# SSM input regrouping: the DRAM round trip through `sU` replaced by SBUF-to-SBUF DMAs on the ACT queue

A Trainium2 kernel in Tile, reviewed for correctness before it was run.

## The reference

~~~python
import math
import jax, jax.numpy as jnp
from jax import lax
import numpy as np
D_MODEL = 1024
BATCH = 1
SEQ = 512
DEPTH = 2
N_MIXERS = 2
N_HEADS = 16
HEAD_DIM = D_MODEL // N_HEADS
Q_BLOCK = 128
SSM_GROUP = 16
N_GROUPS = D_MODEL // SSM_GROUP
STATE = 64
D_FF = ((8 * D_MODEL // 3 + 127) // 128) * 128
CONV_W = 3
N_ATTN = (DEPTH + 1) // 2
N_SSM = DEPTH // 2
EPS = 1e-6
DT_MIN = 1e-3
DT_MAX = 1e-1
kernel_name = "hybrid_stickbreak_s5_convffn_adaln"
def rms_norm(x, g):
    xf = x.astype(jnp.float32)
    y = xf * lax.rsqrt(jnp.mean(xf * xf, axis=-1, keepdims=True) + EPS)
    return (y * g.astype(jnp.float32)).astype(x.dtype)
def modulate(h, shift, scale):
    return h * (1 + scale[:, None, :]) + shift[:, None, :]
def stick_breaking_attention(h, w_qkv, w_o):
    b, s, d = h.shape
    q, k, v = jnp.split(h @ w_qkv, 3, axis=-1)
    to_heads = lambda t: t.reshape(b, s, N_HEADS, HEAD_DIM).transpose(0, 2, 1, 3)
    q, k, v = to_heads(q), to_heads(k), to_heads(v)
    kf = k.astype(jnp.float32)
    vf = v.astype(jnp.float32)
    n_blk = s // Q_BLOCK
    qb = q.reshape(b, N_HEADS, n_blk, Q_BLOCK, HEAD_DIM).transpose(2, 0, 1, 3, 4)
    key_pos = jnp.arange(s)
    scale = HEAD_DIM ** -0.5
    def block(args):
        q_blk, blk_idx = args
        q_pos = blk_idx * Q_BLOCK + jnp.arange(Q_BLOCK)
        z = jnp.einsum('bhqd,bhkd->bhqk', q_blk.astype(jnp.float32), kf) * scale
        mask = key_pos[None, :] < q_pos[:, None]
        log_beta = jax.nn.log_sigmoid(z)
        log_1mb = jnp.where(mask, jax.nn.log_sigmoid(-z), 0.0)
        suffix = lax.cumsum(log_1mb, axis=3, reverse=True) - log_1mb
        w = jnp.where(mask, jnp.exp(log_beta + suffix), 0.0)
        o = jnp.einsum('bhqk,bhkd->bhqd', w, vf)
        return o.astype(h.dtype)
    o = lax.map(block, (qb, jnp.arange(n_blk)))
    o = o.transpose(1, 0, 3, 2, 4).reshape(b, s, d)
    return o @ w_o
def s5_ssm(h, w_in, a_re, a_im, log_dt, b_re, b_im, c_re, c_im, d_skip, w_glu, b_glu, w_o):
    b, s, d = h.shape
    u = h @ w_in
    uf = u.astype(jnp.float32)
    ug = uf.reshape(b, s, N_GROUPS, SSM_GROUP)
    lam = lax.complex(a_re.astype(jnp.float32), a_im.astype(jnp.float32))
    dt = jnp.exp(log_dt.astype(jnp.float32))[:, None]
    lam_bar = jnp.exp(lam * dt)
    b_mat = lax.complex(b_re.astype(jnp.float32), b_im.astype(jnp.float32))
    b_bar = ((lam_bar - 1) / lam)[..., None] * b_mat
    bu = jnp.einsum('gph,bsgh->bsgp', b_bar, ug.astype(jnp.complex64))
    a_seq = jnp.broadcast_to(lam_bar, (1, s, N_GROUPS, STATE))
    def combine(e1, e2):
        a1, x1 = e1
        a2, x2 = e2
        return a2 * a1, a2 * x1 + x2
    _, states = lax.associative_scan(combine, (a_seq, bu), axis=1)
    c_mat = lax.complex(c_re.astype(jnp.float32), c_im.astype(jnp.float32))
    y = jnp.einsum('ghp,bsgp->bsgh', c_mat, states).real.reshape(b, s, d)
    y = (y + d_skip.astype(jnp.float32) * uf).astype(h.dtype)
    z = jax.nn.gelu(y)
    g = z * jax.nn.sigmoid(z @ w_glu + b_glu)
    return g @ w_o
def conv_ffn(h, w_up, conv_w, conv_b, w_down):
    up = h @ w_up
    up = lax.conv_general_dilated(
        up, conv_w[:, None, :], window_strides=(1,), padding=[(CONV_W - 1, 0)],
        dimension_numbers=('NWC', 'WIO', 'NWC'), feature_group_count=2 * D_FF) + conv_b
    gate, val = jnp.split(up, 2, axis=-1)
    return (jax.nn.silu(gate) * val) @ w_down
def setup_inputs(seed: int = 0) -> dict:
    key = jax.random.key(seed)
    ks = iter(jax.random.split(key, 40))
    nrm = lambda shape, std: jax.random.normal(next(ks), shape, jnp.float32) * std
    D, G, P, H, F = D_MODEL, N_GROUPS, STATE, SSM_GROUP, D_FF
    n_idx = jnp.arange(P, dtype=jnp.float32)
    inp = {}
    inp["x"] = nrm((BATCH, SEQ, D), 1.0)
    inp["c"] = nrm((BATCH, D), 1.0)
    inp["norm_mix"] = 1.0 + nrm((DEPTH, D), 0.02)
    inp["norm_ffn"] = 1.0 + nrm((DEPTH, D), 0.02)
    inp["w_mod"] = nrm((DEPTH, D, 6 * D), 0.5 * D ** -0.5)
    inp["b_mod"] = nrm((DEPTH, 6 * D), 0.02)
    inp["w_qkv"] = nrm((N_ATTN, D, 3 * D), D ** -0.5)
    inp["w_o_attn"] = nrm((N_ATTN, D, D), D ** -0.5)
    inp["w_in_ssm"] = nrm((N_SSM, D, D), D ** -0.5)
    inp["a_re"] = -0.5 + nrm((N_SSM, G, P), 0.01)
    inp["a_im"] = math.pi * n_idx + nrm((N_SSM, G, P), 0.01)
    inp["log_dt"] = jax.random.uniform(next(ks), (N_SSM, G), jnp.float32,
                                       math.log(DT_MIN), math.log(DT_MAX))
    inp["b_re"] = nrm((N_SSM, G, P, H), (2 * H) ** -0.5)
    inp["b_im"] = nrm((N_SSM, G, P, H), (2 * H) ** -0.5)
    inp["c_re"] = nrm((N_SSM, G, H, P), (2 * P) ** -0.5 * 4.0)
    inp["c_im"] = nrm((N_SSM, G, H, P), (2 * P) ** -0.5 * 4.0)
    inp["d_skip"] = nrm((N_SSM, D), 1.0)
    inp["w_glu"] = nrm((N_SSM, D, D), D ** -0.5)
    inp["b_glu"] = nrm((N_SSM, D), 0.02)
    inp["w_o_ssm"] = nrm((N_SSM, D, D), D ** -0.5)
    inp["w_up"] = nrm((DEPTH, D, 2 * F), D ** -0.5)
    inp["conv_w"] = nrm((DEPTH, CONV_W, 2 * F), CONV_W ** -0.5)
    inp["conv_b"] = nrm((DEPTH, 2 * F), 0.02)
    inp["w_down"] = nrm((DEPTH, F, D), F ** -0.5)
    inp["norm_out"] = 1.0 + nrm((D,), 0.02)
    inp["w_fin"] = nrm((D, 2 * D), 0.5 * D ** -0.5)
    inp["b_fin"] = nrm((2 * D,), 0.02)
    return inp
def reference(x, c, norm_mix, norm_ffn, w_mod, b_mod, w_qkv, w_o_attn, w_in_ssm,
              a_re, a_im, log_dt, b_re, b_im, c_re, c_im, d_skip, w_glu, b_glu, w_o_ssm,
              w_up, conv_w, conv_b, w_down, norm_out, w_fin, b_fin):
    c_act = jax.nn.silu(c)
    for i in range(DEPTH):
        mod = c_act @ w_mod[i] + b_mod[i]
        sh1, sc1, g1, sh2, sc2, g2 = jnp.split(mod, 6, axis=-1)
        h = modulate(rms_norm(x, norm_mix[i]), sh1, sc1)
        j = i // N_MIXERS
        if i % N_MIXERS == 0:
            y = stick_breaking_attention(h, w_qkv[j], w_o_attn[j])
        else:
            y = s5_ssm(h, w_in_ssm[j], a_re[j], a_im[j], log_dt[j], b_re[j], b_im[j],
                       c_re[j], c_im[j], d_skip[j], w_glu[j], b_glu[j], w_o_ssm[j])
        x = x + g1[:, None, :] * y
        h = modulate(rms_norm(x, norm_ffn[i]), sh2, sc2)
        x = x + g2[:, None, :] * conv_ffn(h, w_up[i], conv_w[i], conv_b[i], w_down[i])
    fin = c_act @ w_fin + b_fin
    sh, sc = jnp.split(fin, 2, axis=-1)
    return modulate(rms_norm(x, norm_out), sh, sc)
_drawn_inputs = setup_inputs
def setup_inputs(seed=0):
    import zlib
    import numpy as np
    out = dict(_drawn_inputs(seed))
    spreads = {}
    factors = {'norm_mix': 8.0,
     'norm_ffn': 7.087,
     'a_re': 64.0,
     'b_im': 2.688,
     'c_im': 2.677,
     'b_glu': 64.0,
     'conv_b': 7.45,
     'norm_out': 8.333,
     'b_re': 2.978,
     'c_re': 2.949,
     'b_fin': 2.902}
    for name, (base, spread) in spreads.items():
        noise = np.random.default_rng([zlib.crc32(name.encode()), seed]).standard_normal(out[name].shape)
        drawn = base * np.exp(spread * noise) if base else spread * noise
        out[name] = __import__('jax').numpy.asarray(drawn.astype(out[name].dtype))
    for name, factor in factors.items():
        out[name] = (out[name] * factor).astype(out[name].dtype)
    return out
~~~

## The kernel before

This version passed the check below.

Parts that the change does not touch are left out, as marked.

~~~python
import math
from contextlib import ExitStack, contextmanager
import concourse.bass as bass
import concourse.tile as tile
from concourse import mybir
F32 = mybir.dt.float32
F32R = mybir.dt.float32r
BF16 = mybir.dt.bfloat16
I32 = mybir.dt.int32
AF = mybir.ActivationFunctionType
ALU = mybir.AluOpType
PSUM = bass.MemoryType.PSUM
DRAM = bass.MemoryType.DRAM
P = 128
T = 512
D = 1024
KD = D // P
F = 2816
NF = F // P
NH = 16
HD = 64
NG = 64
NPAIR = NG // 2
GROUPS = (8, 8, 6)
CH = 8
NC = T // CH
EPS = 1e-6
NW = 5
MIDK = 1
STATK = 0
HEADK = 6
HEADS = (1, 2)
HEADB = (3, 2)
HEADW = (4, 8, 11, 13)
UPRE = 12
NACC = 6
NIDLE = (7, 4, 4)
USTG = (6, 7)
BGU = 2
PACE = 12.0
NHOLD = 2
APIN = 7
FILL = (4, 7, 10, 14)
FILL0 = (8, 10, 12, 14)
FILL7 = (6, 9, 12, 15)
TST = (0, 2, 3)
FINK = 5
FINV = 1
FINA = 8
FINS = 8
FINT = 1
FINL = 1
FORD = (0, 1, 2, 3, 4, 5, 6, 7)
FINC = 512
NGLU = 5
NU = 4
NPRE = 3
KPRE = 5
NWT = 4
MIDN = 2
TAIL = 3
DUP = 's'
QK = 'kq'
BGA = 5
ZM = ((1, 0), (1, 1), (3, 0), (3, 1))
OMB = 9
TAUX = 7
_COLS = [("c0", KD), ("norm_mix", 2 * KD), ("norm_ffn", 2 * KD), ("b_mod", 96), ("norm_out", KD),
         ("b_fin", 16), ("b_glu", KD), ("conv_w", 2 * 3 * 2 * NF), ("conv_b", 2 * 2 * NF),
         ("d_skip", KD), ("log_dt", NPAIR), ("a_re", NPAIR), ("a_im", NPAIR)]
_OFF = {}
# ... lines 72 to 75 left out
NSMALL = _n
NMOD = _OFF["conv_w"]
OUT_SHAPE = (2, D * T // 2)
# ... lines 79 to 81 left out
def _trunk(ctx, tc, I, out, tap):
    nc = tc.nc
    V, S, G, PE, SP = nc.vector, nc.scalar, nc.gpsimd, nc.tensor, nc.sync
    def pool(name, bufs=1, **kw):
        return ctx.enter_context(tc.tile_pool(name=name, bufs=bufs, **kw))
# ... lines 87 to 94 left out
    def bank(p=None, name="ps"):
        p = p or mm
        return p.tile([P, 512], F32, tag="b", name=name)
    x = [xp.tile([P, T], F32, tag=f"x{k}", name=f"x{k}") for k in range(KD)]
    small = cp.tile([P, NSMALL], F32, tag="small", name="small")
    consts = cp.tile([P, 272], F32, tag="consts", name="consts")
    gctx = ExitStack()
    gvp = gctx.enter_context(tc.tile_pool(name="gemv", bufs=1, side="right"))
    cact = gvp.tile([P, D], F32, tag="cact", name="cact")
    crow = wp.tile([P, D], F32, tag="wraw", bufs=3, name="crow")[0:1, :]
    SP.dma_start(crow, I["c"])
    for k in range(KD):
        SP.dma_start(x[k], I["xT"][k * P:(k + 1) * P, :])
    ident = consts[:, 0:128]
    maskf = consts[:, 128:256]
    delta = consts[:, 256:272]
    ones = cp.tile([P, P], F32, tag="ones", name="ones")
    V.memset(ones, 1.0)
    epst = cp.tile([P, 1], F32, tag="epst", name="epst")
    V.memset(epst, EPS)
    maskb = cp.tile([P, T], BF16, tag="maskb", name="maskb")
    def sm(name, i=0, n=KD):
        o = _OFF[name] + i
        return small[:, o:o + n]
    pin = {"head": []}
    line = {}
    def follow(eng, fn):
# ... lines 122 to 124 left out
    def load_w(src, n=D, name="w", own=None, lined=False):
        raw = wp.tile([P, D], F32, tag="wraw", bufs=3, name=name + "_r")
        if isinstance(own, list):
            pin["load"] = SP.dma_start(raw, src)
            cols = slice(0, D // 2), slice(D // 2, D)
            for q, cs in enumerate(cols):
# ... lines 131 to 134 left out
        if own:
            wh, wl = (own.tile([P, D], F32R, tag=name + g, name=name + g) for g in ("_h", "_l"))
        else:
            wh = wp.tile([P, D], F32R, tag="wH", bufs=NW, name=name + "_h")
            wl = wp.tile([P, D], F32R, tag="wL", bufs=NW, name=name + "_l")
        pin["load"] = SP.dma_start(raw[:, :n], src)
        order = follow if lined else lambda eng, fn: fn()
        order("S", lambda: S.activation(wh[:, :n], raw[:, :n], AF.Copy))
        pin["split"] = order("V", lambda: V.tensor_tensor(wl[:, :n], raw[:, :n], wh[:, :n].bitcast(F32), ALU.subtract))
        return wh, wl
    def mm3(ps, lhs, rhs, start, stop, pinned=False):
# ... lines 146 to 151 left out
    def head_w(srcs, nm):
        hx = ExitStack()
        own = hx.enter_context(tc.tile_pool(name=f"hw{nm}", bufs=1, side="right", reuse_waits="tile"))
# ... lines 155 to 159 left out
    raw = cp.tile([P, 112], F32, tag="modraw", name="modraw")
    mod = cp.tile([P, 112], F32, tag="mod", name="mod")
    G.memset(raw, 0.0)
    def gemv_step(col, pinned=True, w=None, load=True, lined=False):
        if w is None:
            w = gvp.tile([P, D], F32, tag="wg", bufs=2, name=f"wg{col}")
        if load:
            SP.dma_start(w, I["w_modT"][col * P:(col + 1) * P, :])
        mul = lambda: V.scalar_tensor_tensor(w, w, 1.0, cact, ALU.mult, ALU.mult, accum_out=raw[:, col:col + 1])
        ins = follow("V", mul) if lined else mul()
# ... lines 170 to 191 left out
    def scale_of(name, l, base):
        a = cp.tile([P, KD], F32, tag=f"A{name}{l}", name=f"A{name}{l}")
        V.scalar_tensor_tensor(a, mod[:, base:base + KD], 1.0, sm(name, l * KD), ALU.add, ALU.mult)
        return a
    HALF = (slice(0, T // 2), slice(T // 2, T))
    FULL = slice(0, T)
    def new_acc():
        return np_.tile([P, T], F32, tag="acc", bufs=1, name="acc")
    def acc_sq(acc, k, cr=FULL):
        if k == 0:
            S.activation(acc[:, cr], x[0][:, cr], AF.Square)
        else:
            sq = np_.tile([P, T], F32, tag="sq", bufs=2, name="sq")
            S.activation(sq[:, cr], x[k][:, cr], AF.Square)
            V.tensor_tensor(acc[:, cr], acc[:, cr], sq[:, cr], ALU.add)
    def rstd_new(acc):
        return dict(acc=acc, ps=bank(aux, "stat"), dg=np_.tile([P, T], F32, tag="dg", bufs=1, name="dg"), bc={})
    def pe_pin(ins):
        tc.keep_in_program_order(ins)
    def sqrt_table():
        warm = np_.tile([P, 64], F32, tag="warm", bufs=1, name="warm")[:, 0:1]
        tc.keep_in_program_order(S.activation(warm, ones[:, 0:1], AF.Sqrt))
    def rstd_y(R, cr, pinned=False, more=(), between=lambda: None):
# ... lines 215 to 224 left out
        v, sd, y, t = (np_.tile([P, 4], F32, tag=g, bufs=2, name=g)[:, :t1 - t0] for g in ("nv", "nsd", "ny", "ntm"))
# ... lines 226 to 245 left out
    def new_h():
        hh = [hp_.tile([P, T], F32R, tag=f"hH{k}", name=f"hH{k}") for k in range(KD)]
        hl = [hp_.tile([P, T], F32R, tag=f"hL{k}", name=f"hL{k}") for k in range(KD)]
        return hh, hl
    def half_cols(ap, cr):
        return ap.rearrange("p (j c) -> p j c", j=CH)[:, :, cr.start // CH:cr.stop // CH]
    def norm_tile(h, k, bc, a, b, cr=FULL, pinned=False, first=None, mid=None):
        n = cr.stop - cr.start
        t = np_.tile([P, T], F32, tag="nt1", bufs=2, name="nt1")[:, :n]
        u = np_.tile([P, T], F32, tag="nt2", bufs=1, name="nt2")[:, :n]
        for part in HALF if cr == FULL and isinstance(bc, dict) else (cr,):
            src = bc[part.start] if isinstance(bc, dict) else bc
            pin["nt"] = V.tensor_tensor(t[:, part.start - cr.start:part.stop - cr.start], x[k][:, part], src[:, part], ALU.mult)
        hh, hl = h[0][k][:, cr], h[1][k][:, cr]
        hf = hh.bitcast(F32)
        keep = pe_pin if pinned else lambda ins: None
        keep(pin["nt"])
        if first:
            first()
# ... lines 265 to 271 left out
        keep(dve)
        pin["head"].append([act, aff, dve])
    def head_mm(R, h, a, b, hd):
        pin["head"] = []
        todo = [(k, HALF[0]) for k in range(HEADK)] + [(k, HALF[1]) for k in range(HEADK)] + [(k, FULL) for k in range(HEADK, KD)]
        made = 0
# ... lines 278 to 288 left out
    def behind_head(pins=None):
        with ExitStack() as st:
            for ins in pin["head"][-1] if pins is None else pins:
                st.enter_context(tc.issue_after(ins.ins))
            yield
    def resid(mt, ps, gate, cr, acc2, perm, lined=False):
        xs, pv = x[mt][:, cr], ps[:, cr]
        if perm:
            xs = xs.rearrange("p (c j) -> p j c", j=CH)
            pv = half_cols(ps, cr)
        add = lambda: V.scalar_tensor_tensor(xs, pv, gate, xs, ALU.mult, ALU.add)
# ... lines 300 to 302 left out
    def out_proj(wsrc, rhs, gcol, acc2, nm, tail=TAIL, perm=False, n=D, after=lambda: None, part=(), last=None, head=None, getw=None, step=lambda: None, early={}):
# ... lines 304 to 335 left out
        if head:
            pin["hw"] = head_w(*head)
        sqrt_table()
        R = rstd_new(acc2)
# ... lines 340 to 359 left out
    def ffn(l, R, prep=None, last=None, hook=lambda: None):
# ... lines 361 to 364 left out
        with ExitStack() as fc:
            fp = fc.enter_context(tc.tile_pool(name=f"ffn{l}", bufs=1, reuse_waits="tile"))
# ... lines 367 to 381 left out
            def conv(i, s, ps):
                mt = s * NF + i
                ca = fp.tile([P, T], F32, tag=f"ca{s}", bufs=2, name=f"ca{s}")
# ... lines 385 to 391 left out
            def unit_out(i, j, pss, nxt=lambda: None):
# ... lines 393 to 396 left out
                m = fp.tile([P, T], F32, tag="gm", bufs=1, name="gm")
                follow("V", lambda: V.tensor_tensor(m, cg, cv, ALU.mult))
                nxt()
                gh = fp.tile([P, T], F32R, tag=f"gH{j}", name=f"gH{i}")
                gl = fp.tile([P, T], F32R, tag=f"gL{j}", name=f"gL{i}")
# ... lines 402 to 413 left out
            for gi, gn in enumerate(GROUPS):
# ... lines 415 to 418 left out
                if gi == 0:
                    hx, ws = pin["hw"]
                    hd = [(q, s, ws[2 * q + s], bank(name=f"up{l}_{q}_{s}")) for q in range(2) for s in range(2)]
                    head_mm(R, h, a, b, [q[2:] for q in hd])
                    hx.close()
                    for q in range(4):
                        with behind_head(pin["head"][HEADW[q]]):
                            split_next(False)
                    pin["prep"] = [pin["split"]]
                    for q in range(2):
                        gs.append(unit_out(q, q, [hd[2 * q + s][3] for s in range(2)]))
# ... lines 430 to 458 left out
    def attention(acc, late):
        with ExitStack() as av_, ExitStack() as ac:
            vp = av_.enter_context(tc.tile_pool(name="attnv", bufs=1, reuse_waits="tile"))
            otile = lambda i, nm: vp.tile([P, T], F32, tag=f"o{i}", name=nm)
            wgs = vp.tile([P, 4, D], F32, tag="vn", name="wgs")
            def wload(v, k):
                c = mcol(0, v, k)
                pe_pin(SP.dma_start(wgs[:, (2 * k + 1 - v) % 4, :], I["w_modT"][c * P:(c + 1) * P, :]))
            wload(1, 0)
            SP.dma_start(consts, I["consts"])
            SP.dma_start(small[:, :NMOD], I["small"][:, :NMOD])
            wload(0, 0)
            a = cp.tile([P, KD], F32, tag="Amix0", name="Amix0")
            def loads(k):
                for v in (1, 0):
                    wload(v, k)
                raw = wp.tile([P, D], F32, tag="wraw", bufs=3, name=f"wv{k}_r")
                pin["load"] = SP.dma_start(raw, I["w_v"][k * P:(k + 1) * P, :])
                pe_pin(pin["load"])
                return raw
            def high(k):
                w = [wp.tile([P, D], F32R, tag=f"w{g.upper()}", bufs=NW, name=f"wv{k}_{g}") for g in "hl"]
# ... lines 481 to 496 left out
            R = rstd_new(acc)
            R["bc"] = {0: bank(aux, "rbc"), T // 2: bank(name="rbc")}
            rb = np_.tile([P, T], F32, tag="sq", bufs=2, name="rb")
# ... lines 500 to 512 left out
            raw0 = wp.tile([P, D], F32, tag="wraw", bufs=3, name="wv0_r")
            pe_pin(SP.dma_start(raw0, I["w_v"][0:P, :]))
            wv0 = [wp.tile([P, D], F32R, tag=f"w{g.upper()}", bufs=NW, name=f"wv0_{g}") for g in "hl"]
            def high0(q):
# ... lines 517 to 530 left out
            raws = {1: loads(1)}
            SP.dma_start(small[:, NMOD:], I["small"][:, NMOD:])
            raws[2] = loads(2)
            for q, cr in enumerate(HALF):
# ... lines 535 to 540 left out
            for k in range(1, KD):
# ... lines 542 to 553 left out
                w = nxt[0]
            last_load = pin["load"]
            G.memset(maskb[:, :T - P], 0.0)
            G.tensor_scalar(maskb[:, T - P:], maskf, -1.0, 1.0, ALU.mult, ALU.add)
            vn = vp.tile([P, 4, D], F32, tag="vn", name="vn")
# ... lines 559 to 566 left out
            warm = np_.tile([P, 64], F32, tag="warm", bufs=1, name="warm")[:, 0:1]
            pe_pin(S.activation(warm, ones[:, 0:1], AF.Sigmoid))
            ap = ac.enter_context(tc.tile_pool(name="attn", bufs=1, reuse_waits="tile"))
            kz = [[ap.tile([P, T], F32R, tag=f"kz{b}{h2}", name=f"kz{b}{h2}") for h2 in range(2)] for b in range(2)]
# ... lines 571 to 573 left out
            with behind_head([last_load]):
                SP.dma_start(sV[0:1, :].rearrange("o (a b) -> (o a) b", a=16), kz[0][0][HD:HD + 16, :D // 16].bitcast(F32))
            vs = [otile(i, f"vs{i}") for i in range(8)]
            for i in range(8):
                nb, tt = divmod(i, 4)
                SP.dma_start(sV[1 + tt * P:1 + (tt + 1) * P, nb * 512:(nb + 1) * 512], vn[:, tt, nb * 512:(nb + 1) * 512])
            for i in range(8):
                nb, tt = divmod(i, 4)
                SP.dma_start(vs[i], sV[tt * P:(tt + 1) * P, nb * 512:(nb + 1) * 512])
            for i in range(8):
                nb, tt = divmod(i, 4)
# ... lines 585 to 590 left out
            def proj(pr):
                units, r = [], [None, None]
                qk[pr] = r
                def unit(s, w, ps, k):
# ... lines 595 to 598 left out
                    if s:
                        kl = kz[pr % 2]
                        st = [ap.tile([P, T], F32R, tag=g, bufs=2, name=f"{g}{pr}") for g in ("kA", "kB")]
                    else:
                        st = [np_.tile([P, T], F32, tag=g, bufs=2, name=f"q_{g}{pr}").bitcast(F32R) for g in ("sq", "nt1")]
                    for h2, (t, own, other) in enumerate(((st[0], lo, hi), (st[1], hi, lo))):
                        S.activation(t[own], ps[own], AF.Copy)
                        if s:
                            if DUP == "d":
                                SP.dma_start(t[other], t[own])
                            elif DUP == "s":
                                S.activation(t[other], ps[own], AF.Copy)
# ... lines 611 to 622 left out
            def z_row(pr, i):
# ... lines 624 to 635 left out
                for h2 in range(2):
                    om = ap.tile([P, T], F32, tag="om", bufs=OMB, name="om")
                    S.activation(om[:, :n], zs[h2][:, :n], AF.Sigmoid, scale=-scale)
                    pin["scan"] = V.tensor_tensor_scan(om[:, :n][:, ::-1], om[:, :n][:, ::-1], maskb[:, T - n:][:, ::-1], 1.0, ALU.mult, ALU.max)
                    wts[pr][h2][i] = om
            wT = {}
            def t_grp(pr, gi):
                js = ((0,), (1,), (2, 3))[gi]
                for h2 in range(2):
# ... lines 645 to 652 left out
                    t = ap.tile([P, T], F32, tag="wT", bufs=NWT, name="wT")
# ... lines 654 to 724 left out
            window(7, wo_units(range(KPRE), range(3)), FILL7)
            with behind_head([pin["scan"]]):
                bg(4, False)
            early = {mt: load_w(wsrc(mt), name=f"wo{mt}") for mt in (3, 4)}
# ... lines 729 to 733 left out
            R = out_proj(wsrc, list(zip(oh, ol)), mcol(0, 2, 0), acc2, "wo", part=[(w, ps, 7) for w, ps in part], early=early,
                         head=([up_src(0, q, s) for q in range(2) for s in range(2)], "upo"))
        return R
    sB = dram.tile([8, P, 2, 512], F32, tag="sB", name="sB")
    sC = dram.tile([8, P, 8, P], F32, tag="sC", name="sC")
    sT = dram.tile([8, P, 8, P], F32, tag="sT", name="sT")
    sR = dram.tile([8, P, 2, 256], F32, tag="sR", name="sR")
    sL = dram.tile([2, 8, NPAIR * P], F32, tag="sL", name="sL")
    decay = cp.tile([P, NPAIR], F32, tag="decay", name="decay")
    def ssm_prep(fc):
        pp = fc.enter_context(tc.tile_pool(name="prep", bufs=1, reuse_waits="tile"))
        E = G
# ... lines 746 to 754 left out
        def gen():
            pw = pp.tile([P, 2, 9, NPAIR], F32, tag="pw", name="pw")
            npi = pp.tile([P, 9, NPAIR], F32, tag="npi", name="npi")
            fr, fi = (pp.tile([P, NPAIR], F32, tag=g, name=g) for g in ("fr", "fi"))
            tc1 = ExitStack()
            pt_ = tc1.enter_context(tc.tile_pool(name="prept", bufs=1, reuse_waits="tile"))
            def v32(tag, n=NPAIR, dt=F32):
                return pt_.tile([P, n], dt, tag=tag, name=tag)
            def expo(dst, src):
                xx, k, r, p = (v32(f"e{q}") for q in range(4))
                ki = v32("eki", dt=I32)
                MAGIC = 12582912.0
# ... lines 767 to 785 left out
            NA = 9
            an, k, co, si = (pt_.tile([P, NA, NPAIR], F32, tag=g, name=g) for g in ("an", "sk", "co", "si"))
            for q in range(NA):
                V.tensor_scalar(an[:, q, :], ph, float(1 << q), None, ALU.mult)
            MAGIC = 12582912.0
# ... lines 791 to 807 left out
            tmp, tmp2 = (pt_.tile([P, 3, NPAIR], F32, tag=g, name=g) for g in ("c1", "c2"))
# ... lines 809 to 828 left out
            lf = pt_.tile([P, 2, 8, NPAIR], F32, tag="lf", name="lf")
            lt1, lt2 = (pt_.tile([P, 8, NPAIR], F32, tag=g, name=g) for g in ("lt1", "lt2"))
# ... lines 831 to 833 left out
            def lf_out():
# ... lines 835 to 837 left out
                lt = pt_.tile([P, 4, P], F32, tag="lt", name="lt")
                S.activation(lt.rearrange("p m n -> p (m n)"), pt, AF.Copy)
                SP.dma_start(sL.rearrange("r (s a) (q n) -> (a q) (r s) n", s=2, n=P), lt)
            HP = NPAIR // 2
            for hb in range(2):
                ps_ = slice(hb * HP, (hb + 1) * HP)
                tb = pt_.tile([P, 2, HP, NC], F32, tag="tb", name="tb")
                tt = pt_.tile([P, 2, HP, 32], F32, tag="tt", name="tt")
# ... lines 846 to 859 left out
            pb = tc2.enter_context(tc.tile_pool(name="prepb", bufs=1, reuse_waits="tile"))
            kza = pb.tile([P, 2, 112 + P], F32, tag="kz", name="kz")
            bda = pb.tile([P, 2, 2, 4, 32], F32, tag="bd", name="bd")
            E.memset(kza[:, :, :112], 0.0)
            E.memset(bda, 0.0)
            t1 = pb.tile([P, 4 * 144], F32, tag="t1", name="t1")
            t2 = pb.tile([P, 4 * 144], F32, tag="t2", name="t2")
            bb = pb.tile([P, 2, NPAIR, 16], F32, tag="bb", name="bb")
            ball = pb.tile([P, 2, NPAIR, 16], F32, tag="bl", name="ball")
            for ri in range(2):
                SP.dma_start(ball[:, ri].rearrange("p a b -> p (a b)"), I[("b_re", "b_im")[ri]])
            def v3(t):
                return t[:, :512].rearrange("p (q o) -> p q o", o=16)
            cmul(bb[:, 0], bb[:, 1], ball[:, 0], ball[:, 1], bcast(fr, 16), bcast(fi, 16), v3(t1), v3(t2))
            def direct(bi, bd, cl):
# ... lines 875 to 881 left out
                for j in range(8):
                    SP.dma_start(sT[bi].rearrange("(h j) g c -> j g h c", j=8)[j], kz[:, 112 - 16 * j:240 - 16 * j])
            def held(out, in_):
                tc.keep_in_program_order(SP.dma_start(out, in_))
            def load_bl(bi):
                lam = pb.tile([P, 2, 512], F32, tag="lam", name="lam")
                bt = pb.tile([P, 2, 512], F32, tag="bt", name="bt")
# ... lines 889 to 893 left out
            def cl_out(bi, cl):
                for ri in range(2):
                    for g2 in range(2):
                        held(sC[bi, ri * 64:ri * 64 + 64].rearrange("n (q g) c -> g n q c", g=2)[g2],
                             cl[g2 * 64:g2 * 64 + 64, ri, :, 1:, :].rearrange("n q a h -> n q (a h)"))
            owe = None
            nxt = load_bl(0)
            for bi in range(8):
                qs = slice(bi * 4, bi * 4 + 4)
                if owe:
                    cl_out(bi - 1, owe[2])
                bc = pb.tile([P, 2, 4, 16], F32, tag="bc", name="bc")
                for ri in range(2):
                    held(bc[:, ri].rearrange("p a b -> p (a b)"), I[("c_re", "c_im")[ri]][:, bi * 64:(bi + 1) * 64])
                bl = pb.tile([P, 2, 512], F32, tag="bl", name="bl")
                lam, bt = nxt
                cmul(bl[:, 0], bl[:, 1], lam[:, 0], lam[:, 1], bt[:, 0], bt[:, 1], t1[:, :512], t2[:, :512])
                yield
                held(sB[bi].rearrange("p r n -> p (r n)"), bl.rearrange("p r n -> p (r n)"))
                if bi < 7:
                    nxt = load_bl(bi + 1)
                if owe:
                    direct(*owe)
                cl = pb.tile([P, 2, 4, 9, 16], F32, tag="cl", name="cl")
                def v4(t):
                    return t[:, :4 * 144].rearrange("p (q a h) -> p q a h", q=4, a=9)
                def cpv(ap):
                    v = ap[:, :, qs].rearrange("p a q -> p q a")
                    return v.rearrange("p q (a o) -> p q a o", o=1).to_broadcast([P, 4, 9, 16])
                def cv(ri):
                    return bc[:, ri].rearrange("p q (o h) -> p q o h", o=1).to_broadcast([P, 4, 9, 16])
                E.tensor_tensor(v4(t1), cv(0), cpv(pw[:, 0]), ALU.mult)
                E.tensor_tensor(v4(t2), cv(1), cpv(npi), ALU.mult)
                E.tensor_tensor(cl[:, 0], v4(t1), v4(t2), ALU.add)
                E.tensor_tensor(v4(t1), cv(0), cpv(npi), ALU.mult)
                E.tensor_tensor(v4(t2), cv(1), cpv(pw[:, 0]), ALU.mult)
                E.tensor_tensor(cl[:, 1], v4(t1), v4(t2), ALU.subtract)
                bd = bda[:, bi % 2]
                for g2 in range(2):
                    rr = slice(g2 * 64, g2 * 64 + 64)
                    E.tensor_copy(bd[rr, :, :, g2 * 16:g2 * 16 + 16], bb[rr, :, qs, :])
                owe = bi, bd, cl
                yield
            cl_out(7, owe[2])
            direct(*owe)
            tc2.close()
        g = gen()
        def step():
            try:
                with behind_head(), behind_head(pin["prep"]):
                    next(g)
                return True
            except StopIteration:
                return False
        return step
    sU = dram.tile([8, CH, P, NC], F32, tag="sU", name="sU")
    sV = dram.tile([T + 1, D], F32, tag="sV", name="sV")
    def ssm(R):
        b = mod[:, mcol(1, 0, 0):mcol(1, 0, 0) + KD]
        a = scale_of("norm_mix", 1, mcol(1, 1, 0))
        h = new_h()
        with ExitStack() as zc:
            zp = zc.enter_context(tc.tile_pool(name="ssz", bufs=1, reuse_waits="tile"))
            zf = [zp.tile([P, T], F32, tag=f"z{k}", name=f"z{k}") for k in range(KD)]
            blk = [dict() for _ in range(8)]
            with ExitStack() as sc:
                tp = sc.enter_context(tc.tile_pool(name="sst", bufs=1, reuse_waits="tile"))
                def load_scan(bi):
                    d = blk[bi]
                    d["B"] = tp.tile([P, 2, 512], F32, tag="pB", bufs=2, name="pB")
                    d["R"] = tp.tile([P, 2, 256], F32, tag="pR", bufs=2, name="pR")
                    for g, src in (("B", sB), ("R", sR)):
                        follow("P", lambda: SP.dma_start(d[g].rearrange("p r n -> p (r n)"), src[bi].rearrange("p r n -> p (r n)")))
                def load_out(bi):
                    d = blk[bi]
                    d["T"] = tp.tile([P, 8, P], F32, tag="pT", bufs=2, name="pT")
                    d["C"] = tp.tile([P, 8, P], F32, tag="pC", bufs=2, name="pC")
                    for g, src in (("T", sT), ("C", sC)):
                        follow("P", lambda: SP.dma_start(d[g].rearrange("p r n -> p (r n)"), src[bi].rearrange("p r n -> p (r n)")))
                for bi in range(2):
                    load_scan(bi)
                for bi in range(2):
                    load_out(bi)
                hx, ws = pin["hw"]
                hd = [(ws[bi], bank(name=f"u{bi}")) for bi in range(4)]
                head_mm(R, h, a, b, hd)
                hx.close()
                sp = sc.enter_context(tc.tile_pool(name="ssm", bufs=1, reuse_waits="tile"))
                dense = []
                def run(n):
                    for q in range(min(n, len(dense))):
                        dense.pop(0)()
                def mm(*q, **kw):
                    pe_pin(PE.matmul(*q, **kw))
                def u_out(bi, ps):
                    d = blk[bi]
                    ut = sp.tile([P, CH, NC], F32, tag="ut", bufs=2, name="ut")
                    S.activation(ut, ps.rearrange("p (c j) -> p j c", j=CH), AF.Copy)
                    S.dma_start(sU[bi].rearrange("j p c -> p j c"), ut)
                    u = d["u"] = sp.tile([P, 8, NC], F32, tag="u", bufs=NU, name="u")
                    pin["u"] = SP.dma_start(u.rearrange("p g c -> p (g c)"), sU[bi].rearrange("j (h g) c -> h j (g c)", g=8))
                for bi in range(4):
                    u_out(bi, hd[bi][1])
                u_loads = pin["u"]
                bg(2)
                rhos = [sp.tile([P, 4, NC], F32, tag=f"rho{q}", name=f"rho{q}") for q in range(2)]
                sts = [sp.tile([P, 8, NC], F32, tag=f"st{q}", name=f"st{q}") for q in range(2)]
                for q in range(2):
                    V.memset(rhos[q][:, :, 0:1], 0.0)
                    V.memset(sts[q][:, :, 0:1], 0.0)
                def st_scan(bi):
                    d = blk[bi]
                    u = d["u"]
                    rho = rhos[bi % 2]
                    S.activation(rho[:, :, 1:], decay[:, bi * 4:bi * 4 + 4].rearrange("p (q o) -> p q o", o=1).to_broadcast([P, 4, NC - 1]), AF.Copy)
                    pv = bank(aux, name=f"pv{bi}")
                    for q in range(4):
                        for ri in range(2):
                            for g2 in range(2):
                                mm(pv[g2 * 64:g2 * 64 + 64, ri * 256 + q * 64:ri * 256 + q * 64 + 64],
                                   d["B"][:, ri, q * P + g2 * 64:q * P + g2 * 64 + 64], u[:, 2 * q + g2, :], start=True, stop=True)
                    R = d["R"]
                    v2 = pv.rearrange("p (r n) -> p r n", r=2)
                    cosb, sinb = (R[:, q:q + 1, :].to_broadcast([P, 2, 256]) for q in range(2))
                    rho = rho.rearrange("p q c -> p (q c)")
                    def tmp(tag, bufs=1):
                        return sp.tile([P, 2, 256], F32, tag=tag, bufs=bufs, name=tag)
                    m1, m2, vr = tmp("m1", 2), tmp("m2"), tmp("vr")
                    V.tensor_tensor(m1, v2, cosb, ALU.mult)
                    V.tensor_tensor(m2, v2[:, ::-1, :], sinb, ALU.mult)
                    for ri in range(2):
                        V.tensor_tensor(m1[:, ri], m1[:, ri], m2[:, ri], (ALU.add, ALU.subtract)[ri])
                        V.tensor_tensor_scan(vr[:, ri], rho, m1[:, ri], 0.0, ALU.mult, ALU.add)
                    s1, s2 = tmp("m1", 2), tmp("m2")
                    V.tensor_tensor(s1, vr, cosb, ALU.mult)
                    V.tensor_tensor(s2, vr[:, ::-1, :], sinb, ALU.mult)
                    for ri in range(2):
                        pin["comb"] = V.tensor_tensor(s1[:, ri], s1[:, ri], s2[:, ri], (ALU.subtract, ALU.add)[ri])
                    st = d["st"] = sts[bi % 2]
                    for ri in range(2):
                        for g2 in range(2):
                            S.activation(st[ri * 64:ri * 64 + 64].rearrange("p (q g) c -> p q g c", g=2)[:, :, g2, 1:],
                                         s1[g2 * 64:g2 * 64 + 64, ri].rearrange("p (q c) -> p q c", q=4)[:, :, :NC - 1], AF.Copy)
                def st_out(bi):
                    d = blk[bi]
                    u, st = d["u"], d["st"]
                    py = bank(aux, name=f"py{bi}")
                    for src, tab in ((u, "T"), (st, "C")):
                        for q in range(4):
                            for g2 in range(2):
                                mm(py[g2 * 64:g2 * 64 + 64, q * P:(q + 1) * P], src[:, 2 * q + g2, :], d[tab][:, 2 * q + g2, :],
                                   start=tab == "T" and q == 0, stop=tab == "C" and q == 3)
                    yn = d["yn"] = sp.tile([P, 8, 4, 16], F32, tag="yn", bufs=2, name="yn")
                    S.activation(yn.rearrange("p i q h -> p q i h"), py.rearrange("p (q i h) -> p q i h", q=4, i=8), AF.Copy)
                def st_tr(bi):
                    yn = blk[bi]["yn"]
                    for i in range(4):
                        pe_pin(PE.transpose(pz[:, i * P:(i + 1) * P], yn[:, 2 * i:2 * i + 2].rearrange("p i q h -> p (i q h)"), ident))
                    for i in range(2):
                        for g2 in range(2):
                            S.activation(zf[bi][g2 * 64:g2 * 64 + 64].rearrange("p (a i c) -> p a i c", a=4, i=2)[:, :, i, :],
                                         pz[i * 64:i * 64 + 64].rearrange("p (a g c) -> p a g c", a=4, g=2)[:, :, g2, :], AF.Gelu_apprx_tanh)
                    tap(f"z{bi}", zf[bi])
                def u_units(bi):
                    with behind_head(pin["head"][HEADW[bi - 4]]):
                        w = load_w(I["w_in"][bi * P:(bi + 1) * P, :], name=f"win{bi}")
                    ps = bank(name=f"u{bi}")
                    def unit(k):
                        mm3(ps, wk(w, k), (h[0][k], h[1][k]), k == 0, k == KD - 1, True)
                        if k == KD - 1:
                            u_out(bi, ps)
                    dense.extend(lambda k=k: unit(k) for k in range(KD))
                def glu_units(k):
                    with behind_head([u_loads]):
                        w = load_w(I["w_gluk"][k * P:(k + 1) * P, :], n=NGLU * P, name=f"wglk{k}")
                    S.activation(zh[0][k], zf[k], AF.Copy)
                    V.tensor_tensor(zh[1][k], zf[k], zh[0][k].bitcast(F32), ALU.subtract)
                    dense.extend(lambda mt=mt: mm3(gb[mt], wk(w, mt), (zh[0][k], zh[1][k]), k == 0, k == KD - 1, True) for mt in range(NGLU))
                def glu_w(mt):
                    return load_w(I["w_glu"][(mt - NGLU) * P:(mt - NGLU + 1) * P, :], name=f"wgl{mt}")
                u_units(4)
                u_units(5)
                run(UPRE)
                st_scan(0)
                load_scan(2)
                u_units(6)
                run(USTG[0])
                st_scan(1)
                u_units(7)
                run(USTG[1])
                pz = bank(name="pz")
                gb = None
                for s_ in range(2, 10):
                    st_out(s_ - 2)
                    if s_ < 8:
                        st_scan(s_)
                    if s_ + 1 < 8:
                        load_scan(s_ + 1)
                    if s_ < 8:
# ... lines 1093 to 1100 left out
                    if s_ >= 8:
                        with behind_head([pin["comb"]]):
                            bg(4, False)
                    run(100)
# ... lines 1105 to 1111 left out
            gp = zc.enter_context(tc.tile_pool(name="ssg", bufs=1, reuse_waits="tile"))
            gz = []
            for mt in range(KD):
# ... lines 1115 to 1121 left out
                sg = gp.tile([P, T], F32, tag="sg", bufs=2, name="sgl")
                S.activation(sg, ps, AF.Sigmoid, bias=sm("b_glu", mt, 1))
                V.tensor_tensor(sg, sg, zf[mt], ALU.mult)
                gh = gp.tile([P, T], F32R, tag=f"gzH{mt}", name=f"gzH{mt}")
                gl = gp.tile([P, T], F32R, tag=f"gzL{mt}", name=f"gzL{mt}")
# ... lines 1127 to 1132 left out
            R = out_proj(lambda mt: I["w_os"][mt * P:(mt + 1) * P, :], gz, mcol(1, 2, 0), acc2, "wos", perm=True, after=lambda: bg(min(1, sum(q[0] is not None for q in bgq) - 24)),
# ... lines 1134 to 1142 left out
    for k in range(KD):
        sq = acc if k == 0 else np_.tile([P, T], F32, tag=("sq", "nt1")[k % 2], bufs=2, name="sq")
# ... lines 1145 to 1153 left out
    R = attention(acc, late)
    for k in range(KD):
        tap(f"x1_{k}", x[k])
    R = ffn(0, R, prep=ssm_prep)
    for k in range(KD):
        tap(f"x2_{k}", x[k])
    R = ssm(R)
# ... lines 1161 to 1163 left out
    H = T // 2
    out_t = out[0].rearrange("(d t) -> d t", t=H)
    out_n = out[1].rearrange("(t d) -> t d", d=D)
    with ExitStack() as fctx:
        F_ = {}
        def hook():
            bg(1000)
            gctx.close()
            op = F_["op"] = fctx.enter_context(tc.tile_pool(name="fin", bufs=1, side="right", reuse_waits="tile"))
            F_["a"] = scale_of("norm_out", 0, mcol(2, 1, 0))
            sF = dram.tile([D], F32, tag="sF", name="sF")
            SP.dma_start(sF.rearrange("(k p) -> p k", p=P), b)
            F_["brow"] = op.tile([P, D], F32, tag="brow", name="brow")
            SP.dma_start(F_["brow"], sF.rearrange("(o d) -> o d", o=1).to_broadcast([P, D]))
        ca, cb = HALF
        def last(R):
            op, a, brow = F_["op"], F_["a"], F_["brow"]
            bcs = op.tile([P, H], F32, tag="bcs", name="bcs")
            bci = S.activation(bcs, R["bc"][0][:, ca], AF.Copy)
            sq = op.tile([P, T], F32, tag="sq", name="sq7")
            sqi = V.tensor_tensor(sq[:, cb], x[KD - 1][:, cb], x[KD - 1][:, cb], ALU.mult)
            xa = [op.tile([P, H], F32, tag=f"xa{k}", name=f"xa{k}") for k in range(KD)]
# ... lines 1186 to 1195 left out
            o2 = [op.tile([P, 2, H], F32, tag=f"o2{q}", name="fo") for q in range(4)]
            for q, k in enumerate(FORD):
                t = op.tile([P, H], F32, tag="t", bufs=4, name="ft")
# ... lines 1199 to 1207 left out
                if FORD.index(k ^ 1) < q:
                    SP.dma_start(out_t[(k & 6) * P:((k & 6) + 2) * P, :].rearrange("(k p) t -> p k t", p=P), o2[k // 2])
            n = D // FINC
            for q in [(1, n - 1)] + [(tt, c) for tt in range(2) for c in range(n) if (tt, c) != (1, n - 1)]:
# ... lines 1212 to 1214 left out
                o = op.tile([P, FINC], F32, tag="on", bufs=2 * n, name="fn")
# ... lines 1216 to 1218 left out
                else:
                    V.scalar_tensor_tensor(o, src, y[:, tt:tt + 1], brow[:, cs], ALU.mult, ALU.add)
                SP.dma_start(out_n[tt * P:(tt + 1) * P, cs], o)
        ffn(1, R, last=last, hook=hook)
def _layout(i):
# ... lines 1224 to 1285 left out
def kernel(**inputs):
# ... lines 1287 to 1290 left out
    aps = {k: nc.dram_tensor(f"in_{k}_dram", arrays[f"in_{k}_dram"].shape, F32, kind="ExternalInput").ap()
           for k in (n[3:-5] for n in arrays)}
    out = nc.dram_tensor("out_0_dram", OUT_SHAPE, F32, kind="ExternalOutput").ap()
# ... lines 1294 to 1298 left out
~~~

## The change

The projected SSM input of each 128-channel block must move from channel-major `ut[channel, j, chunk]` to the layout the state matmuls contract over, with partition `h*8+j` and free dims (group, chunk). Instead of storing `ut` to the DRAM scratch `sU` and loading it back with rearranged axes, the new code issues eight direct DMAs per block. Each takes one in-chunk position `ut[:, j, :]` and scatters it to every eighth partition of `u`. This saves an HBM write, its completion latency and the dependent load.

~~~diff
--- before.py
+++ after.py
@@ -988,11 +988,11 @@
                 def u_out(bi, ps):
                     d = blk[bi]
                     ut = sp.tile([P, CH, NC], F32, tag="ut", bufs=2, name="ut")
                     S.activation(ut, ps.rearrange("p (c j) -> p j c", j=CH), AF.Copy)
-                    S.dma_start(sU[bi].rearrange("j p c -> p j c"), ut)
                     u = d["u"] = sp.tile([P, 8, NC], F32, tag="u", bufs=NU, name="u")
-                    pin["u"] = SP.dma_start(u.rearrange("p g c -> p (g c)"), sU[bi].rearrange("j (h g) c -> h j (g c)", g=8))
+                    for j in range(CH):
+                        pin["u"] = S.dma_start(u[j:P:CH], ut[:, j, :])
                 for bi in range(4):
                     u_out(bi, hd[bi][1])
                 u_loads = pin["u"]
                 bg(2)
~~~

## The check

The check is the build for the chip, then a run in the instruction-level simulator with its race detector on. The run must end, and the outputs must be finite and agree with the reference within bounds. The ways it can end:

A. it passes
B. a data race: two accesses to the same memory (SBUF, PSUM or DRAM) that nothing orders, a PSUM bank conflict among them
C. a semaphore race: a wait that different increments can meet, or an increment or clear that is not ordered with a wait and can change what the wait sees
D. deadlock or hang: instructions wait on each other for ever, whether the build finds the cycle, the simulator stops, or the run times out
E. NaN or inf turns up in an output or on the way
F. wrong values: finite, but they differ from the reference by more than the check allows
G. a read of memory that was never written or still holds another tile's data, or an access out of bounds
H. the build refuses the kernel: no space, an operand or instruction that the hardware rules do not allow, or a check of the builder such as low-precision accumulation
I. the chip stops the program with an error

## The review, before the run

**Layout.** The old path stored `sU[j,p,c] = ut[p,j,c]`. It loaded `"j (h g) c -> h j (g c)"` with g=8, so `u[8h+j, g, c] = ut[8h+g, j, c]`. The new path copies `ut[:, j, :]`, [128, 64] in order (p, c) with p = 8h+g, into `u[j:P:CH]`, [16, 8, 64] in order (h, g, c) on partitions 8h+j. Both sides hold 8192 elements and the mapping is the same. For j = 7 the last partition is 127, and all eight j together fill all 128 partitions and 512 columns. Nothing is left unwritten or out of bounds.

**Access patterns.** The two sides have different shapes. The kernel that passed already did this: the old `u` load paired [128, 512] with [16, 8, 512], and `direct` pairs [8, 16, 128] with [128, 128]. The Trainium skill's DMA page says a DMA takes SBUF partitions from dim 0 only. In their own form both sides comply: the source has dim 0 = 128 rows, and the destination has 16 rows in steps of 8, then 512 contiguous floats. A dim-0 partition step of 8 has no visible precedent in this kernel. The one-row rule in the skill's SBUF page is for compute engines. Dtype is F32 on both sides, so HWDGE needs no cast.

**Ordering.** `ut` is written by ACT and read by eight DMAs. `u` is written by eight DMAs on disjoint partitions and read by PE in `st_scan` and `st_out`. All are pool tiles, so Tile generates the waits. If its tracker sees strided rows as overlapping, the DMAs only serialize. Every matmul reads all 128 partitions, so it overlaps all eight writers, whichever `pin["u"]` is last.

**Slots: the new coupling.** Formerly `ut` was freed by a store to DRAM that needed no `u` slot. Now `ut[bi]` is freed only after `u[bi]` has a slot, with `ut` bufs=2 and `NU = 4`.
- `u4` waits for `u0`, released after `st_out(0)`. `u5` waits for `st_out(1)`.
- `ut6` therefore waits for `st_out(0)`, and `ut7` for `st_out(1)`. Until then the PSUM banks of `u6` and `u7` stay held.
- PE is pinned in program order: u4, part of u5, `st_scan(0)`, rest of u5 and 2 units of u6, `st_scan(1)`, 6 of u6 and 1 of u7, then `st_out(0)`. Nothing in `st_out(0)` or `st_out(1)` needs `ut6` or `ut7`.
- `u6` gets `u2`'s slot after `st_out(2)` at s_=4 and is read in `st_scan(6)`. `u7` gets `u3`'s after `st_out(3)` at s_=5 and is read in `st_scan(7)`. Both are in time.
- The ACT instructions of `u_out` and `st_scan` are not pinned, so the scheduler may place the blocked DMAs and `ut6` after the `st_scan` copies.

The risk is `gb`. `pz` plus `NGLU = 5` banks would be six, probably the whole `mm` pool. If the first matmuls into all five `gb` banks came before `st_out(1)` in pinned PE order, then with only six banks the last of them would need `u7`'s bank, which could not be freed, and the build would find a deadlock. The allocation is in lines left out. A GLU step one stage behind, at s_=3, is the natural pipeline, because `z0` is only made from `st_out(0)` at s_=2. That order closes the cycle safely.

**Side effects.** `u_loads` is now an ACT instruction, so `behind_head([u_loads])` in `glu_units` orders the high-part copies on ACT instead of the SP loads. The edge points backwards to u3 and makes no cycle. Load slots still follow code order, so only timing moves. `sU` is now an untouched DRAM tile, probably harmless.

**Semaphores.** 64 DMAs move onto ACT, all with Tile-made increments, and ACT already issued DMAs before. Numerics are unchanged because the move is a pure copy.

Least trust: the `ut`/`u` slot chain against the unseen `gb` allocation, then the partition-strided destination.

A 0.62, B 0.05, C 0.02, D 0.13, E 0.01, F 0.06, G 0.03, H 0.07, I 0.01

Forecast: A

## The result

The version passed the check.

## An earlier try

An earlier version of this change gave wrong values:

~~~text
output 0 (1, 512, 1024): relative error 1.397e-01 (under 2e-2 is asked for); farthest at (0, 0, 419): 2.4648869037628174 for 24.394987106323242
~~~

From that version to this one:

~~~diff
--- before.py
+++ after.py
@@ -985,19 +985,19 @@
                         dense.pop(0)()
                 def mm(*q, **kw):
                     pe_pin(PE.matmul(*q, **kw))
                 def u_out(bi, ps):
                     d = blk[bi]
                     ut = sp.tile([P, CH, NC], F32, tag="ut", bufs=2, name="ut")
                     S.activation(ut, ps.rearrange("p (c j) -> p j c", j=CH), AF.Copy)
                     u = d["u"] = sp.tile([P, 8, NC], F32, tag="u", bufs=NU, name="u")
                     for j in range(CH):
-                        pin["u"] = S.dma_start(u[j * 16:(j + 1) * 16], ut[:, j, :])
+                        pin["u"] = S.dma_start(u[j:P:CH], ut[:, j, :])
                 for bi in range(4):
                     u_out(bi, hd[bi][1])
                 u_loads = pin["u"]
                 bg(2)
                 rhos = [sp.tile([P, 4, NC], F32, tag=f"rho{q}", name=f"rho{q}") for q in range(2)]
                 sts = [sp.tile([P, 8, NC], F32, tag=f"st{q}", name=f"st{q}") for q in range(2)]
                 for q in range(2):
                     V.memset(rhos[q][:, :, 0:1], 0.0)
                     V.memset(sts[q][:, :, 0:1], 0.0)
~~~

## Why

**Layout, settled by the earlier try.** The `T` table, which is contracted with `u`, has its contraction index on partition `h*8+j`: `direct` fills `sT` through `"(h j) g c -> j g h c"` with j=8, so j is the inner index. The old load, `sU[bi].rearrange("j (h g) c -> h j (g c)", g=8)`, gave `u[8h+j, g, c] = ut[8h+g, j, c]`.

The passing line keeps exactly that. `u[j:P:CH]` selects rows 8h+j for h = 0..15. `ut[:, j, :]` runs over p = 8h+g, then c, so the order (h, g, c) is the same on both sides.

The earlier try wrote `u[j * 16:(j + 1) * 16]`, which puts the same 8192 elements on partitions 16j+h. The two numberings agree only where 16j+h = 8h+j, that is 15j = 7h: (0, 0) and (7, 15). Only partitions 0 and 127 were right, and the other 126 held the samples of another in-chunk position `j` or another `h`. Every partition was still written, every shape fitted and every value stayed finite. Only the comparison saw it, with relative error 1.397e-01. The printed diff between the tries is that single slice, so the slice decides.

**Coverage.** Eight sets of 16 rows at step 8 are disjoint and fill 0..127, each row with 8×64 = 512 elements. `st_scan` and `st_out` read `u[:, 2 * q + g2, :]` over all partitions, so they depend on all eight DMAs. Tile orders them. The name `pin["u"]` holding only the last DMA does not weaken this, because it is used for placement through `behind_head([u_loads])`, not for the data dependency.

**Slots.** `u` has `NU = 4` slots, so u4 takes the slot of u0, whose last readers are the matmuls of `st_out(0)`. In code order `u_out(4)` comes first: `run(UPRE)` issues all 8 units of u4 and 4 of u5, then come `st_scan(0)` and, at `s_ = 2`, `st_out(0)`. So the waiter, u4's DMAs, stands before the holder.

Those DMAs are now on the ACT queue, and `st_out(0)` needs the `st` copies that ACT makes in `st_scan(0)`. If ACT had to issue them strictly in code order, the DMAs would wait for `st_out(0)` while `st_out(0)` waited for ACT work behind them. What leaves a way out is that neither the DMAs in `u_out` nor the `S.activation` calls in `st_scan` are pinned, so ready ACT work can be placed ahead. Pinning both with `tc.keep_in_program_order` would close that loop (not run).

The same chain reaches `ut`: with two buffers, `ut` of block 6 waits for the DMAs of block 4, and so for `st_out(0)`. The pinned PE order does not need block 6 before that point. Both tries use the same slots, and both ran to the output comparison or beyond, so the chain did not lock in either.

**Operand forms.** The pass shows that the builder and simulator accept a destination stepping 8 partitions in dim 0, against a source with another split of its dims.

**Not settled.** The order the scheduler chose on ACT, the error margin of the passing version, and whether the change saves time are not shown. The bank order between block 7 and `gb` lies in lines left out; the pass says only that it did not deadlock.

## On a chip

The Trainium skill's page "DMA: Bandwidth & Descriptors" says an SBUF-side pattern whose non-leading dim steps whole partitions builds and runs but is mis-addressed on trn2. If the lowering splits the 128 source rows of `ut[:, j, :]` into 16x8 to match the destination, that rule would apply; the lowered form is not shown. Whether a dim-0 step of 8 partitions is measured as good for a DMA destination rests on nothing shown.

## The review in hindsight

The forecast was right, and the deciding step was the index work: "the mapping is the same", reached by writing old and new as `u[8h+j, g, c] = ut[8h+g, j, c]`. The earlier try failed on exactly that index, so the effort went to the right line. A second check was at hand and not used: the `"(h j) g c -> j g h c"` view of `sT` states the layout the consumer needs, without relying on the deleted load.

The slot analysis found the new coupling between `ut` and `u`. It understated one part: "The ACT instructions of `u_out` and `st_scan` are not pinned" was offered as freedom for the scheduler. In fact u4's DMAs stand before `st_scan(0)` in code and wait for `st_out(0)` after it, so moving ACT work past them is needed, not optional. The doubt about `gb` concerned lines left out and was fairly marked as such.

## What to carry to other kernels

When a DRAM round trip with rearranged axes is replaced by direct copies, write the partition index of the old load as a formula and compare it with the new slice: `j:P:CH` and `j*16:(j+1)*16` both cover all partitions, and only one is the layout the tables expect. A wrong permutation of this kind can stay finite and in bounds, and in the run here it was the comparison of values that showed it. When such a copy also moves to another engine's queue, list which slot each DMA waits for and check that any work on that engine which the freeing of that slot depends on can still be placed ahead of the DMA.
